# A change to a kernel

A Trainium2 kernel in raw Bass. Each change is traced through the code before it is run; then its result is given, and at the end why.

## The inputs

From the reference program:

~~~python
D_MODEL = 2048
BATCH = 1
SEQ = 256
DEPTH = 1
CHUNK = 64
Q_BLOCK = 128
D_MIX = D_MODEL
M_HEADS = 4
M_DV = D_MIX // 2 // M_HEADS
M_DQK = M_DV // 2
M_QK = 2 * M_HEADS * M_DQK
CONV_W = 4
A_HEADS = 4
A_DV = D_MIX // 2 // A_HEADS
A_DQK = A_DV // 2
D_FF = -(-8 * D_MODEL // (3 * 256)) * 256
RMS_EPS = 1e-6
NEG = -1e30
IN_SIZES = (M_QK, M_HEADS * M_DV, M_HEADS * M_DV, M_HEADS, M_HEADS,
            A_HEADS * 2 * A_DQK, A_HEADS * 2 * A_DQK, A_HEADS * A_DV)
N_IN = sum(IN_SIZES)
kernel_name = 'hymba_mlstm_diffattn_block'
_drawn_inputs = setup_inputs
def setup_inputs(seed: int = 0) -> dict:
    key = jax.random.key(seed)
    ks = jax.random.split(key, 20)
    f32 = jnp.float32
    def nrm(k, shape, scale):
        return jax.random.normal(k, shape, f32) * scale
    return {
        'x': nrm(ks[0], (BATCH, SEQ, D_MODEL), 1.0),
        'norm1_w': 1.0 + nrm(ks[1], (DEPTH, D_MODEL), 0.02),
        'w_in': nrm(ks[2], (DEPTH, D_MODEL, N_IN), D_MODEL ** -0.5),
        'conv_w': nrm(ks[3], (DEPTH, CONV_W, M_QK), CONV_W ** -0.5),
        'conv_b': nrm(ks[4], (DEPTH, M_QK), 0.02),
        'i_bias': nrm(ks[5], (DEPTH, M_HEADS), 0.1),
        'f_bias': jnp.linspace(3.0, 6.0, M_HEADS, dtype=f32)[None, :] + nrm(ks[6], (DEPTH, M_HEADS), 0.1),
        'm_norm_w': 1.0 + nrm(ks[7], (DEPTH, M_HEADS, M_DV), 0.02),
        'q_norm_w': 1.0 + nrm(ks[8], (DEPTH, A_DQK), 0.02),
        'k_norm_w': 1.0 + nrm(ks[9], (DEPTH, A_DQK), 0.02),
        'lambda_q1': nrm(ks[10], (DEPTH, A_DQK), 0.1),
        'lambda_k1': nrm(ks[11], (DEPTH, A_DQK), 0.1),
        'lambda_q2': nrm(ks[12], (DEPTH, A_DQK), 0.1),
        'lambda_k2': nrm(ks[13], (DEPTH, A_DQK), 0.1),
        'a_norm_w': 1.0 + nrm(ks[14], (DEPTH, A_HEADS, A_DV), 0.02),
        'w_out': nrm(ks[15], (DEPTH, D_MIX, D_MODEL), D_MIX ** -0.5),
        'norm2_w': 1.0 + nrm(ks[16], (DEPTH, D_MODEL), 0.02),
        'w_gate': nrm(ks[17], (DEPTH, D_MODEL, D_FF), D_MODEL ** -0.5),
        'w_up': nrm(ks[18], (DEPTH, D_MODEL, D_FF), D_MODEL ** -0.5),
        'w_down': nrm(ks[19], (DEPTH, D_FF, D_MODEL), D_FF ** -0.5),
    }
def setup_inputs(seed=0):
    import zlib
    import numpy as np
    out = dict(_drawn_inputs(seed))
    spreads = {}
    factors = {'conv_b': 8.0,
     'i_bias': 8.0,
     'm_norm_w': 8.0,
     'q_norm_w': 4.743,
     'k_norm_w': 4.469,
     'a_norm_w': 5.546,
     'norm2_w': 4.558}
    for name, (base, spread) in spreads.items():
        noise = np.random.default_rng([zlib.crc32(name.encode()), seed]).standard_normal(out[name].shape)
        drawn = base * np.exp(spread * noise) if base else spread * noise
        out[name] = __import__('jax').numpy.asarray(drawn.astype(out[name].dtype))
    for name, factor in factors.items():
        out[name] = (out[name] * factor).astype(out[name].dtype)
    return out
~~~

## The kernel

This version passes the check below. Parts that the changes do not touch are left out, as marked.

~~~python
import math
from collections import namedtuple
from contextlib import ExitStack
import numpy as np
import concourse.bass as bass
from concourse import mybir
F32 = mybir.dt.float32
F32R = mybir.dt.float32r
ALU = mybir.AluOpType
ACT = mybir.ActivationFunctionType
AX = mybir.AxisListType
P = 128
SEQ = 256
TT = SEQ // P
D = 2048
KT = D // P
D_FF = 5632
KF = D_FF // P
NG = 512
CH = 2 * NG
HEADS = 4
# ... lines 22 to 29 left out
SPLIT = 4
# ... lines 31 to 35 left out
IF_W = 16
GC = KT // 2
IN_CHUNKS = len(IN_COLS) * GC
OUT0 = IN_CHUNKS
OUT_GROUPS = D // NG
FF0 = OUT0 + OUT_GROUPS * GC
FF_SLICES = D_FF // NG
FF_CHUNKS = 2 * GC
DOWN0 = FF0 + FF_SLICES * FF_CHUNKS
CHUNKS = DOWN0 + 2 * KF
Step = namedtuple("Step", "kind index load part pair")
# ... lines 47 to 53 stand in the diff
E7, E5, E6, E3 = range(4)
def sum_place(k):
    m = k // 4
# ... lines 57 to 73 stand in the diff
                steps.append(Step(kind, count[kind], load, 0, 0))
                load += 1
            count[kind] += 1
    for p in range(2):
        starts.append(len(steps))
        k = 0
        while k < KF:
            if k in DOWN_PAIRS[p]:
                add_pair(k)
                k += 2
            else:
                steps.append(Step("one", k, load, 0, 0))
# ... lines 86 to 96 stand in the diff
R_N1, R_N2, R_MN, R_AN, R_CW, R_CB, R_QN, R_KN, R_LAM = 0, 16, 32, 40, 48, 80, 88, 89, 90
N_PAR = 94
AT_GATES, AT_GATE_TURN, AT_ROWS, AT_COLS = 10, 14, 18, 28
AT_SCORE = [39 + 5 * h for h in range(HEADS)]
AT_PT = [p + 4 for p in AT_SCORE]
AT_PV = [p + 5 for p in AT_SCORE]
AT_Y = [p + 7 for p in AT_SCORE]
AT_CONV = [GC * (G_MQ + 1) + 9, GC * (G_MK + 1) + 7]
# ... lines 105 to 108 left out
LAG = 3
def hybrid_block_kernel(nc, x, x_turned, params, gate_bias, gate_w, weights, out):
    ctx = ExitStack()
    with ctx:
        def sb(name, shape, dt=F32, stack=ctx, parts=P):
            return stack.enter_context(nc.sbuf_tensor(name, [parts] + shape, dt))
        def sem(name):
            return ctx.enter_context(nc.semaphore(name))
        res = sb("res", [TT, D])
        act_hi = sb("act_hi", [KT, SEQ], F32R)
        act_lo = sb("act_lo", [KT, SEQ], F32R)
# ... lines 120 to 122 left out
        stage = sb("stage", [TT, NG])
        scaled = sb("scaled", [TT, NG])
        gated = sb("gated", [TT, NG])
# ... lines 126 to 134 left out
        r2 = small[:, 24:26]
# ... lines 136 to 210 left out
        ff = ExitStack()
        hid_hi = sb("hid_hi", [KF, SEQ], F32R, ff)
        hid_lo = sb("hid_lo", [KF, SEQ], F32R, ff)
        third_hi = sb("third_hi", [NG], F32R, ff)
        third_lo = sb("third_lo", [NG], F32R, ff)
        sum_hi = hid_hi[:, KF - 4:KF, :].rearrange("p k s -> p (k s)")
        sum_lo = hid_lo[:, KF - 4:KF, :].rearrange("p k s -> p (k s)")
# ... lines 218 to 220 left out
        acc = [ctx.enter_context(nc.psum_tensor(f"acc{i}", [P, NG], F32)) for i in range(4)]
        aux = [ctx.enter_context(nc.psum_tensor(f"aux{i}", [P, NG], F32)) for i in range(4)]
        e_step = sem("e_step")
        e_summed = sem("e_summed")
        e_hi_done = sem("e_hi_done")
        e_lo_done = sem("e_lo_done")
        t13_ready = sem("t13_ready")
        t2_ready = sem("t2_ready")
        t4_ready = sem("t4_ready")
# ... lines 230 to 236 stand in the diff
        full_ready = sem("full_ready")
        down_e_step = sem("down_e_step")
        down_e_ready = sem("down_e_ready")
        down_e_hi = sem("down_e_hi")
        down_e_lo = sem("down_e_lo")
# ... lines 242 to 250 left out
        chunk_used = sem("chunk_used")
# ... lines 252 to 264 left out
        turned = sem("turned")
        scaled_ready = sem("scaled_ready")
        turn_hi = sem("turn_hi")
        turn_lo = sem("turn_lo")
# ... lines 269 to 323 left out
        x1_ready = sem("x1_ready")
        x1_squared = sem("x1_squared")
        x1_tot = sem("x1_tot")
        x1_root = sem("x1_root")
        r2_ready = sem("r2_ready")
        gate_act = sem("gate_act")
        hid_ready = sem("hid_ready")
        hid_turned = sem("hid_turned")
# ... lines 332 to 398 left out
        def _(pe):
            def chunk(n, slot, banks, kts, width, hi, lo, first, last, by_bank=False, is_first=False):
                pe.wait_ge(*((first_lo, 1) if is_first else (lo_done, n + 1)))
                for j in range(width):
                    for kk, k in enumerate(kts):
                        if is_first and kk:
                            pe.wait_ge(x_lo_done, 2)
                            pe.wait_ge(lo_done, 1)
                        cols = slice(NG * (kk * width + j), NG * (kk * width + j + 1))
                        for t in range(TT):
                            tok = slice(P * t, P * (t + 1))
                            bank = banks[t][j]
                            pe.matmul(bank[:], hi[:, k, tok], w_lo[:, slot, cols],
                                      start=first and kk == 0, stop=False)
                            pe.matmul(bank[:], lo[:, k, tok], w_hi[:, slot, cols], start=False, stop=False)
                            mm = pe.matmul(bank[:], hi[:, k, tok], w_hi[:, slot, cols], start=False,
                                           stop=last and kk == len(kts) - 1)
                            if by_bank:
                                mm.then_inc(bank_done, 1)
                if not by_bank:
                    mm.then_inc(chunk_used, 1)
            def turn(src, banks, done):
                for t in range(TT):
                    for b in range(4):
                        mm = pe.transpose(banks[t][:, P * b:P * (b + 1)], src[:, t, P * b:P * (b + 1)], ident[:])
                    mm.then_inc(done, 1)
# ... lines 425 to 489 left out
            def turn_mqk(j):
# ... lines 491 to 495 left out
                for b in range(HEADS):
                    for t in range(TT):
                        o = SEQ * (b % 2) + P * t
                        mm = pe.transpose(aux[b // 2][:, o:o + P], stage[:, t, P * b:P * (b + 1)], ident[:])
# ... lines 500 to 523 left out
            for n in range(IN_CHUNKS):
# ... lines 525 to 529 left out
                banks = acc[2 * (g % 2):2 * (g % 2) + 2]
# ... lines 531 to 564 left out
            for n in range(OUT0, FF0):
                g, c = divmod(n - OUT0, GC)
                if c == 0:
                    if g < 2:
                        pe.wait_ge(acc_free, len(IN_COLS) - 1 + g)
                    else:
                        pe.wait_ge(x1_ready, 2 * (g - 1))
                if g == 0 and c == 4:
                    pe.wait_ge(turn_lo, 2)
                if g == 0 and c == 6:
                    pe.wait_ge(turn_lo, 4)
                k = (2 * c + KT // 2) % KT
                banks = acc[2 * (g % 2):2 * (g % 2) + 2]
                chunk(n, n % SPLIT, [[b] for b in banks], (k, k + 1), 1, y_hi, y_lo, c == 0, c == GC - 1)
                if n == AT_MY[1]:
                    pe.wait_ge(stage_ready, 16)
                    pe.wait_ge(turn_lo, 2)
                    turn(stage, aux[0:2], turned)
                if g >= 1 and c == LAG:
# ... lines 584 to 605 stand in the diff
                pe.matmul(bank[:], lo, w_hi[:, slot, cols], start=False, stop=False)
                return pe.matmul(bank[:], hi, w_hi[:, slot, cols], start=False, stop=stop)
            def tile(k, t):
                tok = slice(P * t, P * (t + 1))
                return act_hi[:, k, tok], act_lo[:, k, tok]
            def summed(e, j):
                if j == 2:
                    return third_hi[:, P * e:P * (e + 1)], third_lo[:, P * e:P * (e + 1)]
                cols = slice(2 * P * e + P * j, 2 * P * e + P * (j + 1))
                return sum_hi[:, cols], sum_lo[:, cols]
            def ff_pair(i, n, j):
                q1, q5, q7, q6 = aux[2], aux[3], aux[0], aux[1]
                k, begin, end = PAIR_K[j], j == 0, j == N_PAIRS - 1
                pe.wait_ge(lo_done, n + 1)
# ... lines 620 to 629 stand in the diff
                three(acc[1], *tile(k + 1, 1), (n + 3) % SPLIT, 0, False, end)
                three(q6, *summed(E6, j), (n + 3) % SPLIT, 1, begin, end).then_inc(chunk_used, 1)
# ... lines 632 to 641 stand in the diff
                        banks = acc[0:2] if st.kind == "g" else acc[2:4]
# ... lines 643 to 664 stand in the diff
                return hid_hi[:, k, tok], hid_lo[:, k, tok]
            def hidden_sum(e, k):
                g, a = sum_place(k)
                o = 8 * P * g + 2 * P * e + P * a
                return down_hi[:, o:o + P], down_lo[:, o:o + P]
            def down_pair(p, n, k):
                banks = [[acc[0], aux[2], acc[1]], [acc[2], aux[0], acc[3]]][p]
                q1, q5, q7, q6 = [[acc[2], acc[3], aux[0], aux[1]], [acc[0], acc[1], aux[2], aux[3]]][p]
                begin, end = k == DOWN_PAIRS[p][0], k == DOWN_PAIRS[p][-1]
                if p == 0:
                    pe.wait_ge(hid_lo_done, 2 * FF_SLICES)
# ... lines 676 to 680 left out
                three(q1, *hidden_tile(k, 0), n % SPLIT, 0, begin, end).then_inc(chunk_used, 1)
                pe.wait_ge(lo_done, n + 2)
                three(banks[0], *hidden_tile(k + 1, 0), (n + 1) % SPLIT, 0, False, False)
                three(banks[1], *hidden_sum(E3, k), (n + 1) % SPLIT, 1, False, False).then_inc(chunk_used, 1)
                pe.wait_ge(lo_done, n + 3)
                three(q5, *hidden_sum(E5, k), (n + 2) % SPLIT, 0, begin, end)
                three(q7, *hidden_sum(E7, k), (n + 2) % SPLIT, 1, begin, end).then_inc(chunk_used, 1)
                pe.wait_ge(lo_done, n + 4)
                three(banks[2], *hidden_tile(k + 1, 1), (n + 3) % SPLIT, 0, False, False)
                three(q6, *hidden_sum(E6, k), (n + 3) % SPLIT, 1, begin, end).then_inc(chunk_used, 1)
            for p in range(2):
                banks = [[[acc[0], aux[2]], [acc[1], aux[3]]], [[acc[2], aux[0]], [acc[3], aux[1]]]][p]
                for n in range(DOWN_START[p], (DOWN_START + [len(PLAN)])[p + 1]):
# ... lines 694 to 701 stand in the diff
                        pe.wait_ge(hid_lo_done, 2 * (k // 4 + 1))
                    if p == 0 and k == KF - 4:
                        pe.wait_ge(hid_lo_done, 2 * FF_SLICES)
                    if st.kind == "pair" and st.part == 0:
                        down_pair(p, n, k)
                    if st.kind == "one":
                        chunk(n, n % SPLIT, banks, (k,), 2, hid_hi, hid_lo,
# ... lines 709 to 712 left out
        def _(act):
            steps = [0]
            def then(ins):
                steps[0] += 1
                ins.then_inc(act_step, 1)
                act.wait_ge(act_step, steps[0])
            def split_hi(n):
                st = PLAN[n]
                src, cols = st.load + (st.part in (1, 3)), slice(0, NG if st.kind == "pair" and st.part == 0 else CH)
                if st.part == 2:
                    act.wait_ge(t13_ready, st.pair + 1)
                elif st.part == 3:
                    act.wait_ge(t4_ready, st.pair + 1)
                else:
                    act.wait_ge(raw_landed[src % RAW], 16 * (src // RAW + 1))
                if n >= SPLIT:
                    act.wait_ge(chunk_used, n - (SPLIT - 1))
                act.activation(w_hi[:, n % SPLIT, cols], w_raw[:, src % RAW, cols], ACT.Copy).then_inc(hi_done, 1)
            def turned_hi(dst, j, t):
                act.wait_ge(scaled_ready, j)
                act.activation(dst, scaled[:, t, :].rearrange("p (k s) -> p k s", k=4),
                               ACT.Copy).then_inc(turn_hi, 1)
            act.dma_start(par[:], params).then_inc(par_landed, 16)
            def x_hi(b):
                act.wait_ge(xt_landed[b], 16)
                for k in range(xt_parts[b].start, xt_parts[b].stop):
                    act.activation(act_hi[:, k, :], xt[:, k, :], ACT.Copy,
                                   scale=par[:, R_N1 + k:R_N1 + k + 1]).then_inc(x_hi_done, 1)
# ... lines 741 to 747 left out
            def small_work(n):
# ... lines 749 to 763 left out
                if 1 <= g <= 4 and c == LAG - 1:
                    act.wait_ge(chunk_used, g * GC)
                    banks = acc[2 * ((g - 1) % 2):2 * ((g - 1) % 2) + 2]
# ... lines 767 to 779 left out
                if 5 <= g <= 10 and c == LAG - 1:
                    act.wait_ge(chunk_used, g * GC)
                    banks = acc[2 * ((g - 1) % 2):2 * ((g - 1) % 2) + 2]
                    for t in range(TT):
                        if g - 1 < G_MQ:
                            o = NG * (g - 1 - G_AV)
                            dst, src, done = av[:, t, o:o + NG], banks[t][:], av_ready
                        elif g - 1 < G_MV:
                            dst, src, done = stage[:, t, :], banks[t][:], stage_ready
                            act.wait_ge(*((qk_turned, 8) if g - 1 == G_MQ else (m_turned, 1)))
                        else:
                            o = 2 * (g - 1 - G_MV)
                            dst = mv[:, t, o:o + 2, 0:DV]
                            src, done = banks[t][:].rearrange("p (h d) -> p h d", h=2), mv_ready
# ... lines 794 to 804 left out
                for h in range(HEADS):
# ... lines 806 to 821 left out
                    if n == AT_PV[h] + 2:
# ... lines 823 to 831 left out
                        for t in range(TT):
                            s = act.activation(gated[:, t, DV:2 * DV], aux[3][:, DV * t:DV * (t + 1)], ACT.Copy,
                                               scale=y_f[:, t:t + 1])
# ... lines 835 to 840 left out
                if g in (G_MQ + 1, G_MK + 1) and c == 2 * LAG:
# ... lines 842 to 845 left out
                    for b in range(HEADS):
                        act.activation(conv[:, b, :], aux[b // 2][:, SEQ * (b % 2):SEQ * (b % 2 + 1)],
                                       ACT.Identity, bias=par[:, R_CB + 4 * j + b:R_CB + 4 * j + b + 1],
                                       scale=par[:, R_CW + 24 + 4 * j + b:R_CW + 24 + 4 * j + b + 1]
# ... lines 850 to 870 left out
                if n == AT_MPV[3] + LAG:
                    act.wait_ge(m_var, 1)
                    act.activation(m_root, m_v2, ACT.Sqrt, bias=eps, scale=1.0 / DV).then_inc(m_rooted, 1)
                if n in (AT_MY[0] - 1, AT_MY[1] - 1):
                    j = int(n > AT_MY[0])
                    act.wait_ge(chunk_used, (G_MO + j + 1) * GC)
                    if j:
                        act.wait_ge(stage_ready, 14)
                    for t in range(TT):
                        act.activation(gated[:, t, :], acc[2 * j + t][:], ACT.Sigmoid,
                                       scale=r1[:, t:t + 1]).then_inc(sig_done, 1)
# ... lines 882 to 885 left out
            def x1_squares(g):
                act.wait_ge(x1_ready, 2 * g + 2)
                for t in range(TT):
                    s = act.activation(gated[:, t, :], res[:, t, NG * g:NG * (g + 1)], ACT.Square,
                                       accum_out=ss_x1[:, t, g:g + 1])
                s.then_inc(x1_squared, 1)
            def x1_hi(g):
                for t in range(TT):
                    turned_hi(act_hi[:, 4 * g:4 * g + 4, P * t:P * (t + 1)], 5 + 2 * g + t, t)
            def hidden_hi(i):
                for t in range(TT):
# ... lines 897 to 912 stand in the diff
            act.activation(gated[:, 0, 0:1], stage[:, 0, 0:1], ACT.Copy)
            act.wait_ge(par_landed, 16)
            act.wait_ge(xt_landed[0], 16)
            for k in range(2):
                act.activation(act_hi[:, k, :], xt[:, k, :], ACT.Copy,
                               scale=par[:, R_N1 + k:R_N1 + k + 1]).then_inc(x_hi_done, 1)
                if k == 0:
                    act.wait_ge(first_landed, 16)
                    act.activation(w_hi[:, 0, 0:NG], w_raw[:, 0, 0:NG], ACT.Copy).then_inc(first_hi, 1)
                else:
                    act.wait_ge(raw_landed[0], 16)
                    act.activation(w_hi[:, 0, NG:CH], w_raw[:, 0, NG:CH], ACT.Copy).then_inc(hi_done, 1)
            for n in range(FF0):
                if n:
                    split_hi(n)
                small_work(n)
                if n > OUT0 + GC and (n - OUT0) % GC == LAG - 1:
# ... lines 930 to 967 stand in the diff
                split_hi(n)
                if c == 2 * LAG:
                    hidden_hi(FF_SLICES)
                if c - 2 in SUM_AT and DOWN_PAIRS[0]:
                    g = SUM_AT.index(c - 2)
                    act.wait_ge(down_e_ready, g + 1)
                    act.wait_ge(chunk_used, DOWN_START[0])
                    act.activation(down_hi[:, 8 * P * g:8 * P * (g + 1)], gated[:].rearrange("p a n -> p (a n)"),
                                   ACT.Copy).then_inc(down_e_hi, 1)
                for p in range(2):
                    if DOWN_PAIRS[p] and n == DOWN_PAIR_END[p] + 4:
                        act.wait_ge(chunk_used, DOWN_PAIR_END[p] + 1)
# ... lines 980 to 982 left out
                        act.activation(gated[:, 0, :], (acc[0] if p else acc[2])[:], ACT.Copy).then_inc(down_q1, 1)
        @block.vector
        def _(dve):
            steps = [0]
            def then(*instructions):
# ... lines 988 to 990 left out
                dve.wait_ge(dve_step, steps[0])
            def split_lo(n):
                st = PLAN[n]
                src, cols = st.load + (st.part in (1, 3)), slice(0, NG if st.kind == "pair" and st.part == 0 else CH)
                dve.wait_ge(hi_done, n + 1)
                dve.tensor_tensor(w_lo[:, n % SPLIT, cols], w_raw[:, src % RAW, cols],
                                  w_hi[:, n % SPLIT, cols].bitcast(F32), ALU.subtract).then_inc(lo_done, 1)
                if st.kind == "pair" and st.part < 2:
                    weight_sums(n, st)
            def weight_sums(n, st):
# ... lines 1001 to 1003 left out
                if st.part == 0:
                    dve.wait_ge(raw_landed[a + 1], 16 * (st.load // RAW + 1))
# ... lines 1006 to 1035 left out
            def small_work(n):
# ... lines 1037 to 1207 left out
                if n in (AT_MY[0] - 1, AT_MY[1] - 1):
                    j = int(n > AT_MY[0])
                    if j:
                        dve.wait_ge(turned, 2)
# ... lines 1212 to 1235 left out
            def x1_group(g):
                dve.wait_ge(chunk_used, OUT0 + (g + 1) * GC)
                for t in range(TT):
                    r = res[:, t, NG * g:NG * (g + 1)]
                    dve.tensor_tensor(r, r, acc[2 * (g % 2) + t][:], ALU.add).then_inc(x1_ready, 1)
            def x1_block(g):
                weighted(aux[0:2], R_N2 + 4 * g)
                weighted_lo(act_hi[:, 4 * g:4 * g + 4, :], act_lo[:, 4 * g:4 * g + 4, :])
# ... lines 1244 to 1254 stand in the diff
                for t in range(TT):
                    dve.wait_ge(hid_hi_done, 2 * i + t - 1)
# ... lines 1257 to 1262 stand in the diff
                    dve.wait_ge(par_landed, 16)
                    for k in range(2):
                        dve.wait_ge(x_hi_done, k + 1)
                        dve.scalar_tensor_tensor(out=act_lo[:, k, :], in0=xt[:, k, :],
                                                 scalar=par[:, R_N1 + k:R_N1 + k + 1],
                                                 in1=act_hi[:, k, :].bitcast(F32), op0=ALU.mult,
                                                 op1=ALU.subtract).then_inc(x_lo_done, 1)
                        half = slice(NG * k, NG * (k + 1))
                        dve.wait_ge(*((first_hi, 1) if k == 0 else (hi_done, 1)))
                        dve.tensor_tensor(w_lo[:, 0, half], w_raw[:, 0, half], w_hi[:, 0, half].bitcast(F32),
                                          ALU.subtract).then_inc(first_lo if k == 0 else lo_done, 1)
                else:
                    split_lo(n)
                small_work(n)
                free_group(n)
                if n > OUT0 + GC and (n - OUT0) % GC == LAG - 1:
# ... lines 1279 to 1356 stand in the diff
                    dve.wait_ge(down_e_lo, g)
                parts = [h[:].bitcast(F32).rearrange("p (m f) s -> p m (f s)", f=4)[:, SUM_BLOCKS[g], NG:CH]
                         for h in (hid_hi, hid_lo)]
                dve.wait_ge(hid_lo_done, 2 * FF_SLICES - 2)
                dve.tensor_tensor(scaled[:], parts[0], parts[1], ALU.add).then_inc(full_ready, 1)
            def hidden_sums(g):
                of = scaled[:].rearrange("p a (h t s) -> p a h t s", h=2, t=2)
                e = gated[:].rearrange("p b (e a s) -> p (b e) a s", e=2, a=2)
# ... lines 1365 to 1367 left out
            def hidden_sums_lo(g):
                dve.wait_ge(down_e_hi, g + 1)
                dve.tensor_tensor(down_lo[:, 8 * P * g:8 * P * (g + 1)], gated[:].rearrange("p a n -> p (a n)"),
                                  down_hi[:, 8 * P * g:8 * P * (g + 1)].bitcast(F32),
                                  ALU.subtract).then_inc(down_e_lo, 1)
            def down_products(p, part):
# ... lines 1374 to 1376 left out
                of = [[res[:, t, CH * p + NG * j:CH * p + NG * (j + 1)] for j in range(2)] for t in range(TT)]
                if part == 0:
                    dve.wait_ge(down_q1, p + 1)
                    dve.tensor_tensor(stage[:, 0, :], q6[:], gated[:, 0, :], ALU.subtract).then_inc(down_step, 1)
                    dve.tensor_tensor(of[0][0], of[0][0], q1[:], ALU.add).then_inc(down_step, 1)
                    dve.wait_ge(down_step, o + 1)
                    dve.tensor_tensor(stage[:, 1, :], q7[:], stage[:, 0, :], ALU.subtract).then_inc(down_step, 1)
                    dve.tensor_tensor(gated[:, 1, :], q5[:], stage[:, 0, :], ALU.add).then_inc(down_step, 1)
                else:
                    dve.wait_ge(down_step, o + 4)
                    dve.tensor_tensor(of[1][0], of[1][0], stage[:, 1, :], ALU.add).then_inc(down_step, 1)
                    dve.tensor_tensor(of[0][1], of[0][1], gated[:, 1, :], ALU.add).then_inc(down_step, 1)
                    dve.tensor_tensor(scaled[:, 0, :], gated[:, 1, :], q7[:], ALU.subtract).then_inc(down_step, 1)
                    dve.wait_ge(down_step, o + 7)
                    dve.tensor_tensor(of[1][1], of[1][1], scaled[:, 0, :], ALU.add).then_inc(down_step, 1)
            def output(p):
                banks = [[acc[0], acc[1], aux[2], aux[3]], [acc[2], acc[3], aux[0], aux[1]]][p]
                for j in range(4):
                    if p:
                        dve.wait_ge(bank_done, j + 1)
                    else:
                        dve.wait_ge(chunk_used, DOWN_START[1])
# ... lines 1399 to 1402 left out
                    dve.tensor_tensor(r, r, banks[j][:], ALU.add).then_inc(out_ready, 1)
# ... lines 1404 to 1423 left out
def _chunks(w, cols, k0=0):
    groups = [np.roll(w[:, c:c + NG].reshape(GC, 2, P, NG), -(k0 // 2), axis=0) for c in cols]
    return np.stack(groups).transpose(0, 1, 3, 2, 4).reshape(-1, P, CH)
def kernel(**inputs):
    import concourse.bacc as bacc
    from concourse.bass_utils import run_bass_kernel_spmd
    a = {name: np.asarray(v)[0] for name, v in inputs.items() if name != "x"}
# ... lines 1431 to 1450 stand in the diff
    data = {
        "x": x,
        "x_turned": x[0].T.reshape(KT, P, SEQ).transpose(1, 0, 2),
        "params": np.concatenate(rows).T,
        "gate_bias": np.stack([a["i_bias"], a["f_bias"]], axis=1),
        "gate_w": w_in[:, C_IF:C_IF + 8].reshape(KT, P, 8).transpose(1, 0, 2),
# ... lines 1457 to 1460 left out
    for name, v in data.items():
        v = np.ascontiguousarray(v)
        arrays[f"in_{name}"] = v
        args.append(nc.dram_tensor(f"in_{name}", v.shape, mybir.dt.from_np(v.dtype), kind="ExternalInput").ap())
    args.append(nc.dram_tensor("out_0", (1, SEQ, D), F32, kind="ExternalOutput").ap())
# ... lines 1466 to 1468 left out
~~~

## The check

Each version is built for the chip and then run in the instruction-level simulator with its race detector on. The run must end, and the outputs must be finite and agree with the reference within bounds. A version can fail by a data race, a semaphore race, a deadlock, NaN or inf, wrong values, a read of memory that it has not written, or a refusal by the build. The simulator fills memory that was never written with NaN and refuses most reads of bytes that still belong to an earlier tile.

## Change 1, to the kernel above

~~~diff
--- before.py
+++ after.py
@@ -47,7 +47,9 @@
 SLICE_ORDER = "ggggPguPuPuuu"
 HALF = SLICE_ORDER.count("g")
 N_PAIRS = SLICE_ORDER.count("P")
-PAIR_K = [12, 14, 10][:N_PAIRS]
+PAIR_K = (8, 10, 6)
+PLAIN_K = [k for k in range(0, KT, 2) if k not in PAIR_K]
+FIRST_ORDER = "ggguuPgPgPuuu"
 DOWN_PAIRS = ((18, 22, 26, 30, 34), (6, 10, 14, 18, 22, 26, 30, 34))
 SUM_BLOCKS = (slice(4, 6), slice(6, 8), slice(3, 9, 5), slice(1, 3))
 SUM_AT = (5, 9, 13, 17)
@@ -57,17 +59,17 @@
     g = next(g for g in range(4) if m in range(*SUM_BLOCKS[g].indices(KF // 4)))
     return g, list(range(*SUM_BLOCKS[g].indices(KF // 4))).index(m)
 def plan():
-    steps = [Step("one", n, n, 0, 0) for n in range(FF0 + FF_CHUNKS)]
-    load, pair, starts = FF0 + FF_CHUNKS, 0, []
+    steps = [Step("one", n, n, 0, 0) for n in range(FF0)]
+    load, pair, starts = FF0, 0, []
     def add_pair(index):
         nonlocal load, pair
         for part in range(4):
             steps.append(Step("pair", index, load, part, pair))
         load, pair = load + 2, pair + 1
-    for i in range(1, FF_SLICES):
+    for i in range(FF_SLICES):
         starts.append(len(steps))
         count = {"g": 0, "u": 0, "P": 0}
-        for kind in SLICE_ORDER:
+        for kind in SLICE_ORDER if i else FIRST_ORDER:
             if kind == "P":
                 add_pair(count["P"])
             else:
@@ -86,11 +88,10 @@
                 load, k = load + 1, k + 1
     return steps, starts
 PLAN, STARTS = plan()
-SLICE_START = [FF0] + STARTS[:FF_SLICES - 1]
-DOWN_START = STARTS[FF_SLICES - 1:]
+SLICE_START, DOWN_START = STARTS[:FF_SLICES], STARTS[FF_SLICES:]
 STEPS = SLICE_START[2] - SLICE_START[1]
 LAST_USE = {st.load + (st.part == 3): n for n, st in enumerate(PLAN) if st.kind != "pair" or st.part >= 2}
-PAIR_END = max(c for c in range(STEPS) if PLAN[SLICE_START[1] + c].kind == "pair")
+PAIR_END = [max(c for c in range(STEPS) if PLAN[n + c].kind in ("pair", "g")) for n in SLICE_START]
 EVAC_AT = 20
 DOWN_PAIR_END = [max([n for n in range(DOWN_START[p], len(PLAN)) if PLAN[n].kind == "pair"
                       and (p or n < DOWN_START[1])], default=0) for p in range(2)]
@@ -230,7 +231,7 @@
         q1_copied = sem("q1_copied")
         pre_ready = sem("pre_ready")
         evac_step = sem("evac_step")
-        third_full = sem("third_full")
+        third_ready = sem("third_ready")
         third_step = sem("third_step")
         third_hi_done = sem("third_hi_done")
         third_lo_done = sem("third_lo_done")
@@ -584,22 +585,6 @@
                     pe.wait_ge(x1_ready, 2 * g)
                     pe.wait_ge(turn_lo, 2 + 2 * g)
                     turn(res[:, :, NG * (g - 1):NG * g], aux[0:2], turned)
-            def first_slice():
-                for c in range(FF_CHUNKS):
-                    if c == 0:
-                        pe.wait_ge(x1_ready, 6)
-                    if c == GC:
-                        pe.wait_ge(x1_ready, 8)
-                    if c in (0, 2, 4, 6):
-                        pe.wait_ge(turn_lo, 6 + c)
-                    banks = acc[0:2] if c < GC else acc[2:4]
-                    k = 2 * (c % GC)
-                    chunk(FF0 + c, c % SPLIT, [[b] for b in banks], (k, k + 1), 1, act_hi, act_lo,
-                          c % GC == 0, c % GC == GC - 1)
-                    if c == LAG:
-                        pe.wait_ge(x1_ready, 8)
-                        pe.wait_ge(turn_lo, 10)
-                        turn(res[:, :, NG * 3:NG * 4], aux[0:2], turned)
             def three(bank, hi, lo, slot, half, start, stop):
                 cols = slice(NG * half, NG * (half + 1))
                 pe.matmul(bank[:], hi, w_lo[:, slot, cols], start=start, stop=False)
@@ -620,10 +605,12 @@
                 three(q1, *tile(k, 0), n % SPLIT, 0, begin, end).then_inc(chunk_used, 1)
                 pe.wait_ge(lo_done, n + 2)
                 three(acc[0], *tile(k + 1, 0), (n + 1) % SPLIT, 0, False, end)
-                three(acc[2], *summed(E3, j), (n + 1) % SPLIT, 1, begin, False).then_inc(chunk_used, 1)
+                three(acc[2], *summed(E3, j), (n + 1) % SPLIT, 1, begin and i > 0, False).then_inc(chunk_used, 1)
                 pe.wait_ge(lo_done, n + 3)
-                if begin:
+                if begin and i:
                     pe.wait_ge(hid_lo_done, 2 * i)
+                if begin and not i:
+                    pe.wait_ge(turn_lo, 12)
                 three(q5, *summed(E5, j), (n + 2) % SPLIT, 0, begin, end)
                 three(q7, *summed(E7, j), (n + 2) % SPLIT, 1, begin, end).then_inc(chunk_used, 1)
                 pe.wait_ge(lo_done, n + 4)
@@ -632,10 +619,18 @@
             def ff_slice(i):
                 for n in range(SLICE_START[i], SLICE_START[i] + STEPS):
                     st = PLAN[n]
-                    if n == SLICE_START[i]:
-                        pe.wait_ge(gate_act, 2)
-                        if i >= 2:
-                            pe.wait_ge(pre_ready, 2 * (i - 1))
+                    c = n - SLICE_START[i]
+                    if c == 0:
+                        pe.wait_ge(*((pre_ready, 2 * i) if i else (x1_ready, 6)))
+                    if i == 0 and c == 3:
+                        pe.wait_ge(x1_ready, 8)
+                        pe.wait_ge(turn_lo, 10)
+                        turn(res[:, :, NG * 3:NG * 4], aux[0:2], turned)
+                    if i == 0 and c == FIRST_ORDER.index("P"):
+                        pe.wait_ge(e_lo_done, 1)
+                        pe.wait_ge(third_lo_done, 1)
+                    if i == 0 and st.kind in ("g", "u"):
+                        pe.wait_ge(turn_lo, 6 + 2 * (PLAIN_K[st.index] // 4))
                     if st.kind == "pair" and st.part == 0:
                         ff_pair(i, n, st.index)
                     if st.kind in ("g", "u"):
@@ -643,22 +638,17 @@
                         pe.wait_ge(lo_done, n + 1)
                         for kk in range(2):
                             for t in range(TT):
-                                begin = st.index == 0 and kk == 0 and (st.kind == "g" or t == 1)
+                                begin = st.index == 0 and kk == 0 and (i == 0 or st.kind == "g" or t == 1)
                                 end = st.index == HALF - 1 and kk == 1 and st.kind == "u"
-                                mm = three(banks[t], *tile(2 * st.index + kk, t), n % SPLIT, kk, begin, end)
+                                mm = three(banks[t], *tile(PLAIN_K[st.index] + kk, t), n % SPLIT, kk, begin, end)
                         mm.then_inc(chunk_used, 1)
-                    if n == SLICE_START[i] + 1:
+                    if i and c == 1:
                         turn_hidden(i)
             def turn_hidden(i):
                 pe.wait_ge(hid_ready, i * 2)
                 pe.wait_ge(hid_lo_done, i * 2 - 2)
                 turn(stage, aux[0:2], hid_turned)
-            first_slice()
-            pe.wait_ge(turn_lo, 12)
-            pe.wait_ge(e_lo_done, 1)
-            if N_PAIRS == 3:
-                pe.wait_ge(third_lo_done, 1)
-            for i in range(1, FF_SLICES):
+            for i in range(FF_SLICES):
                 ff_slice(i)
             def hidden_tile(k, t):
                 tok = slice(P * t, P * (t + 1))
@@ -694,8 +684,8 @@
                     st = PLAN[n]
                     k = st.index
                     if p == 0 and k == 0:
-                        pe.wait_ge(pre_ready, 2 * FF_SLICES - 2)
-                        pe.wait_ge(evac_step, 6 * FF_SLICES - 4)
+                        pe.wait_ge(pre_ready, 2 * FF_SLICES)
+                        pe.wait_ge(evac_step, 6 * FF_SLICES - 2)
                     if p == 1 and k == 0 and DOWN_PAIRS[0]:
                         pe.wait_ge(down_step, 8)
                     if p == 0 and k < KF - 4 and k % 4 == 0:
@@ -897,16 +887,13 @@
                     act.wait_ge(hid_turned, i * 2 + (t - 1))
                     act.activation(hid_hi[:, 4 * i - 4:4 * i, P * t:P * (t + 1)],
                                    aux[t][:].rearrange("p (k s) -> p k s", k=4), ACT.Copy).then_inc(hid_hi_done, 1)
-            def first_gate():
-                act.wait_ge(chunk_used, FF0 + GC)
-                if N_PAIRS == 3:
-                    act.wait_ge(third_lo_done, 1)
+            def gate(i):
+                if i:
+                    act.wait_ge(hid_ready, 2 * i)
+                else:
+                    act.wait_ge(r2_ready, 1)
                 for t in range(TT):
-                    act.activation(gated[:, t, :], acc[t][:], ACT.Silu, scale=r2[:, t:t + 1]).then_inc(gate_act, 1)
-            def gate(i):
-                act.wait_ge(hid_ready, 2 * i)
-                for t in range(TT):
-                    act.wait_ge(pre_ready, 2 * i + (t - 1))
+                    act.wait_ge(pre_ready, 2 * i + t + 1)
                     act.activation(gated[:, t, :], scaled[:, t, :], ACT.Silu,
                                    scale=r2[:, t:t + 1]).then_inc(gate_act, 1)
             act.wait_ge(warm_ready, 1)
@@ -930,38 +917,31 @@
                     x1_squares((n - OUT0) // GC - 1)
                 if n > OUT0 + GC and (n - OUT0) % GC == 2 * LAG:
                     x1_hi((n - OUT0) // GC - 1)
-            def first_slice():
-                for c in range(FF_CHUNKS):
-                    split_hi(FF0 + c)
-                    if c == LAG + 2 and N_PAIRS == 3:
-                        act.wait_ge(third_step, 4)
-                        act.activation(third_hi[:], gated[:, 1, :], ACT.Copy).then_inc(third_hi_done, 1)
-                    if c == LAG - 1:
+                if n == OUT0 + 2 * GC + 2 * LAG + 1:
+                    act.wait_ge(third_ready, 1)
+                    act.activation(third_hi[:], stage[:, 0, :], ACT.Copy).then_inc(third_hi_done, 1)
+                if n == OUT0 + 3 * GC + 2 * LAG + 1:
+                    act.wait_ge(e_summed, 1)
+                    act.activation(sum_hi, stage[:].rearrange("p a n -> p (a n)"), ACT.Copy).then_inc(e_hi_done, 1)
+            def ff_slice(i):
+                for c in range(STEPS):
+                    split_hi(SLICE_START[i] + c)
+                    if c == 4 and i:
+                        hidden_hi(i)
+                    if c == LAG - 1 and not i:
                         x1_squares(3)
-                    if c == 2 * LAG:
+                    if c == 2 * LAG and not i:
                         x1_hi(3)
                         act.wait_ge(x1_tot, 1)
                         act.activation(root, tot, ACT.Sqrt, bias=eps, scale=1.0 / D).then_inc(x1_root, 1)
-                    if c == GC + LAG - 1:
-                        act.wait_ge(r2_ready, 1)
-                        first_gate()
-                    if c == GC + LAG:
-                        act.wait_ge(e_summed, 1)
-                        act.activation(sum_hi, stage[:].rearrange("p a n -> p (a n)"),
-                                       ACT.Copy).then_inc(e_hi_done, 1)
-            def ff_slice(i):
-                for c in range(STEPS):
-                    split_hi(SLICE_START[i] + c)
-                    if c == 4:
-                        hidden_hi(i)
                     if c == EVAC_AT:
-                        act.wait_ge(chunk_used, SLICE_START[i] + PAIR_END + 1)
-                        act.wait_ge(hid_ready, 2 * i)
+                        act.wait_ge(chunk_used, SLICE_START[i] + PAIR_END[i] + 1)
+                        if i:
+                            act.wait_ge(hid_ready, 2 * i)
                         act.activation(gated[:, 1, :], aux[2][:], ACT.Copy).then_inc(q1_copied, 1)
                     if c == STEPS - 1:
                         gate(i)
-            first_slice()
-            for i in range(1, FF_SLICES):
+            for i in range(FF_SLICES):
                 ff_slice(i)
             for n in range(DOWN_START[0], len(PLAN)):
                 c = n - DOWN_START[0]
@@ -1244,11 +1224,11 @@
             def hidden(i):
                 dve.wait_ge(chunk_used, (SLICE_START + DOWN_START)[i])
                 dve.wait_ge(gate_act, 2 * i)
-                dve.wait_ge(evac_step, 6 * i - 4)
+                dve.wait_ge(evac_step, 6 * i - 2)
                 for t in range(TT):
                     dve.tensor_tensor(stage[:, t, :], acc[2 + t][:], stage[:, t, :], ALU.add).then_inc(evac_step, 1)
                 for t in range(TT):
-                    dve.wait_ge(evac_step, 6 * i - 3 + t)
+                    dve.wait_ge(evac_step, 6 * i - 1 + t)
                     dve.scalar_tensor_tensor(out=stage[:, t, :], in0=stage[:, t, :], scalar=r2[:, t:t + 1],
                                              in1=gated[:, t, :], op0=ALU.mult, op1=ALU.mult).then_inc(hid_ready, 1)
             def hidden_lo(i):
@@ -1257,6 +1237,24 @@
                     ks, tok = slice(4 * i - 4, 4 * i), slice(P * t, P * (t + 1))
                     dve.tensor_tensor(hid_lo[:, ks, tok], aux[t][:].rearrange("p (k s) -> p k s", k=4),
                                       hid_hi[:, ks, tok].bitcast(F32), ALU.subtract).then_inc(hid_lo_done, 1)
+            def block_sums(of, e, done, step):
+                dve.tensor_tensor(e[E7], of[0][0], of[0][1], ALU.subtract).then_inc(done, 1)
+                dve.tensor_tensor(e[E5], of[0][1], of[1][1], ALU.subtract).then_inc(done, 1)
+                dve.wait_ge(done, step + 1)
+                dve.tensor_tensor(e[E6], e[E7], of[1][1], ALU.add).then_inc(done, 1)
+                dve.wait_ge(done, step + 3)
+                return dve.tensor_tensor(e[E3], of[1][0], e[E6], ALU.subtract)
+            def x1_sums(g):
+                turned_x = scaled[:].rearrange("p t (j h s) -> p t j h s", j=2, h=2)
+                if g == 1:
+                    e = stage[:, 0, :].rearrange("p (e s) -> p e s", e=4)
+                    block_sums([[turned_x[:, t, 1, h, :] for t in range(TT)] for h in range(2)],
+                               [e[:, m, :] for m in range(4)], third_step, 0).then_inc(third_ready, 1)
+                if g == 2:
+                    e = stage[:].rearrange("p a (e j s) -> p (a e) j s", e=2, j=2)
+                    dve.wait_ge(third_lo_done, 1)
+                    block_sums([[turned_x[:, t, :, h, :] for t in range(TT)] for h in range(2)],
+                               [e[:, m] for m in range(4)], e_step, 0).then_inc(e_summed, 1)
             for n in range(FF0):
                 if n == 0:
                     dve.memset(stage[:, 0, 0:SEQ], 0.0).then_inc(warm_ready, 1)
@@ -1279,78 +1277,52 @@
                     x1_group((n - OUT0) // GC - 1)
                 if n > OUT0 + GC and (n - OUT0) % GC == 2 * LAG:
                     x1_block((n - OUT0) // GC - 1)
-            def block_sums(of, e, done, step):
-                dve.tensor_tensor(e[E7], of[0][0], of[0][1], ALU.subtract).then_inc(done, 1)
-                dve.tensor_tensor(e[E5], of[0][1], of[1][1], ALU.subtract).then_inc(done, 1)
-                dve.wait_ge(done, step + 1)
-                dve.tensor_tensor(e[E6], e[E7], of[1][1], ALU.add).then_inc(done, 1)
-                dve.wait_ge(done, step + 3)
-                return dve.tensor_tensor(e[E3], of[1][0], e[E6], ALU.subtract)
-            def first_slice():
-                turned_x = scaled[:].rearrange("p t (j h s) -> p t j h s", j=2, h=2)
-                e = stage[:].rearrange("p a (e j s) -> p (a e) j s", e=2, j=2)
-                third = gated[:, 0, :].rearrange("p (h t s) -> p h t s", h=2, t=2)
-                third_e = gated[:, 1, :].rearrange("p (e s) -> p e s", e=4)
-                for c in range(FF_CHUNKS):
-                    split_lo(FF0 + c)
-                    if c == LAG - 1:
+                    x1_sums((n - OUT0) // GC - 1)
+                if n == OUT0 + 3 * GC - 1:
+                    dve.wait_ge(third_hi_done, 1)
+                    dve.tensor_tensor(third_lo[:], stage[:, 0, :], third_hi[:].bitcast(F32),
+                                      ALU.subtract).then_inc(third_lo_done, 1)
+            def ff_slice(i):
+                for c in range(STEPS):
+                    split_lo(SLICE_START[i] + c)
+                    if c == 1 and not i:
+                        dve.wait_ge(e_hi_done, 1)
+                        dve.tensor_tensor(sum_lo, stage[:].rearrange("p a n -> p (a n)"),
+                                          sum_hi.bitcast(F32), ALU.subtract).then_inc(e_lo_done, 1)
+                    if c == LAG - 1 and not i:
                         x1_group(3)
-                    if c == LAG and N_PAIRS == 3:
-                        dve.wait_ge(x1_squared, 4)
-                        dve.wait_ge(turn_lo, 10)
-                        dve.tensor_tensor(gated[:, 0, :], act_hi[:, 10:12, :].bitcast(F32).rearrange("p k s -> p (k s)"),
-                                          act_lo[:, 10:12, :].bitcast(F32).rearrange("p k s -> p (k s)"),
-                                          ALU.add).then_inc(third_full, 1)
-                        dve.wait_ge(third_full, 1)
-                        block_sums([[third[:, h, t, :] for t in range(TT)] for h in range(2)],
-                                   [third_e[:, m, :] for m in range(4)], third_step, 0).then_inc(third_step, 1)
-                    if c == LAG + 3 and N_PAIRS == 3:
-                        dve.wait_ge(third_hi_done, 1)
-                        dve.tensor_tensor(third_lo[:], gated[:, 1, :], third_hi[:].bitcast(F32),
-                                          ALU.subtract).then_inc(third_lo_done, 1)
-                    if c == 2 * LAG:
+                    if c == 2 * LAG and not i:
                         x1_block(3)
                         dve.wait_ge(x1_squared, 4)
                         dve.tensor_reduce(tot, ss_x1, AX.X, ALU.add).then_inc(x1_tot, 1)
                         dve.wait_ge(x1_root, 1)
                         dve.reciprocal(r2, root).then_inc(r2_ready, 1)
                         dve.wait_ge(r2_ready, 1)
-                    if c == GC:
-                        block_sums([[turned_x[:, t, :, h, :] for t in range(TT)] for h in range(2)],
-                                   [e[:, m] for m in range(4)], e_step, 0).then_inc(e_summed, 1)
-                    if c == GC + LAG + 1:
-                        dve.wait_ge(e_hi_done, 1)
-                        dve.tensor_tensor(sum_lo, stage[:].rearrange("p a n -> p (a n)"),
-                                          sum_hi.bitcast(F32), ALU.subtract).then_inc(e_lo_done, 1)
-                        dve.wait_ge(e_lo_done, 1)
-                        for t in range(TT):
-                            dve.memset(stage[:, t, :], 0.0).then_inc(evac_step, 1)
-            def ff_slice(i):
-                for c in range(STEPS):
-                    split_lo(SLICE_START[i] + c)
-                    if c == LAG - 1:
+                    if c == LAG - 1 and i:
                         hidden(i)
-                    if c == 4:
+                    if c == 4 and i:
                         hidden_lo(i)
                     if c == EVAC_AT:
-                        dve.wait_ge(q1_copied, i)
-                        dve.wait_ge(hid_turned, 2 * i)
+                        dve.wait_ge(q1_copied, i + 1)
+                        if i:
+                            dve.wait_ge(hid_turned, 2 * i)
+                        else:
+                            dve.wait_ge(e_lo_done, 1)
                         dve.tensor_tensor(stage[:, 1, :], aux[1][:], gated[:, 1, :],
                                           ALU.subtract).then_inc(evac_step, 1)
                         dve.tensor_tensor(scaled[:, 0, :], acc[0][:], gated[:, 1, :], ALU.add).then_inc(pre_ready, 1)
-                        dve.wait_ge(evac_step, 6 * i - 1)
-                        dve.wait_ge(pre_ready, 2 * i - 1)
+                        dve.wait_ge(evac_step, 6 * i + 1)
+                        dve.wait_ge(pre_ready, 2 * i + 1)
                         dve.tensor_tensor(gated[:, 1, :], aux[0][:], stage[:, 1, :],
                                           ALU.subtract).then_inc(evac_step, 1)
-                        dve.wait_ge(evac_step, 6 * i)
+                        dve.wait_ge(evac_step, 6 * i + 2)
                         dve.tensor_tensor(scaled[:, 1, :], acc[1][:], gated[:, 1, :], ALU.add).then_inc(pre_ready, 1)
                     if c == EVAC_AT + 1:
                         dve.tensor_tensor(stage[:, 0, :], aux[3][:], stage[:, 1, :], ALU.add).then_inc(evac_step, 1)
-                        dve.wait_ge(evac_step, 6 * i + 1)
+                        dve.wait_ge(evac_step, 6 * i + 3)
                         dve.tensor_tensor(stage[:, 1, :], stage[:, 0, :], aux[0][:],
                                           ALU.subtract).then_inc(evac_step, 1)
-            first_slice()
-            for i in range(1, FF_SLICES):
+            for i in range(FF_SLICES):
                 ff_slice(i)
             def hidden_full(g):
                 if g:
@@ -1431,20 +1403,20 @@
     x = np.ascontiguousarray(inputs["x"])
     w_in = a["w_in"]
     ff = [_chunks(a[name], range(0, D_FF, NG)).reshape(FF_SLICES, GC, P, CH) for name in ("w_gate", "w_up")]
-    pairs = np.concatenate([f[:, HALF:].reshape(FF_SLICES, N_PAIRS, P, 2, NG) for f in ff], axis=-1)
-    pairs = pairs.transpose(0, 1, 3, 2, 4)
-    count, slices = {"g": 0, "u": 0, "P": 0}, []
-    for kind in SLICE_ORDER:
-        j = count[kind]
-        if kind == "P":
-            slices += [pairs[1:, PAIR_K[j] // 2 - HALF, b] for b in range(2)]
-        else:
-            slices.append(ff["gu".index(kind)][1:, j])
-        count[kind] += 1
-    slices = np.stack(slices, axis=1)
+    pairs = np.concatenate([f.reshape(FF_SLICES, GC, P, 2, NG) for f in ff], axis=-1).transpose(0, 1, 3, 2, 4)
+    slices = []
+    for i in range(FF_SLICES):
+        count = {"g": 0, "u": 0, "P": 0}
+        for kind in SLICE_ORDER if i else FIRST_ORDER:
+            j = count[kind]
+            if kind == "P":
+                slices += [pairs[i, PAIR_K[j] // 2, b] for b in range(2)]
+            else:
+                slices.append(ff["gu".index(kind)][i, PLAIN_K[j] // 2])
+            count[kind] += 1
     down = a["w_down"].reshape(KF, P, 2, CH).transpose(2, 0, 1, 3).reshape(-1, P, CH)
     weights = np.concatenate([_chunks(w_in, IN_COLS), _chunks(a["w_out"], range(0, D, NG), KT // 2),
-                              ff[0][0], ff[1][0], slices.reshape(-1, P, CH), down])
+                              np.stack(slices), down])
     rows = [a[name].reshape(-1, P) for name in ("norm1_w", "norm2_w", "m_norm_w", "a_norm_w", "conv_w", "conv_b",
                                                 "q_norm_w", "k_norm_w", "lambda_q1", "lambda_q2", "lambda_k1",
                                                 "lambda_k2")]
~~~

### Trace

1. Hunks, in order.
- Constants: `PAIR_K=(8,10,6)`, `PLAIN_K`, `FIRST_ORDER`.
- `plan()`: slice 0 becomes 22 steps with pairs. `SLICE_START`, `DOWN_START` and the list `PAIR_END` follow.
- Semaphore `third_full` becomes `third_ready`.
- PE: `first_slice` removed. `ff_pair` and `ff_slice` take i = 0 (acc, aux, `turn_lo`, `x1_ready`, `pre_ready`). Down waits move to 22 and 64.
- ACT: `first_gate` removed, `gate(i)` renumbered. `third_hi` is written at OUT0+23 and `sum_hi` at OUT0+31.
- DVE: `block_sums` and `x1_sums` run in the OUT loop on `stage` and `scaled`. `third_lo` is written at OUT0+23, `sum_lo` at c = 1. Evacuation counts are shifted and the `stage` memsets go.
- Host: weights are packed per slice.

2. Plan by hand. `PLAIN_K=[0,2,4,12,14]`. Slice 0: g at c=0,1,2; u at 3,4; P0 at 5–8; g at 9; P1 at 10–13; g at 14; P2 at 15–18; u at 19–21. Other slices: g 0–3, P0 4–7, g 8, u 9, P1 10–13, u 14, P2 15–18, u 19–21. Each has 5 g, 5 u and 3 P, so STEPS is 22 and `PAIR_END` is 18 everywhere. Each slice has 16 loads, so the total is unchanged. `STARTS` has 11 + 2 entries, which the new slicing splits correctly.

3. Could a pair's two loads wrap the raw ring? `raw_landed[a + 1]` with `st.load // RAW` needs no wrap. RAW is left out. Old slices have pairs at load offsets 4, 8 and 11; slice 0 now has 5, 8 and 11. A ring of 8 with FF0 a multiple of 8 gives a = 5, 0, 3, none at the last place. A ring of 4 would already break offset 11. No wrap appears.

4. Host order. `pairs[i, PAIR_K[j] // 2, b]` is (P, CH) with gate then up columns, and `ff[...][i, PLAIN_K[j] // 2]` is (P, CH). The stack has 176 entries in plan order. The device uses `tile(PLAIN_K[st.index] + kk, t)` and `PAIR_K[j]`, which match.

5. Sums. `x1_sums(g)` runs at OUT0+14, +22 and +30 for g = 0, 1, 2. For g=1 `scaled` holds blocks 4–7, and j=1 selects 6,7, which is `PAIR_K[2]`. For g=2 j selects 8,9 and 10,11, pairs 0 and 1. Flat places are e*256+j*128 for `sum` and e*128 for `third`, exactly as `summed` reads. `block_sums` increments `done` three times and its waits are 1 and 3; the last result increments `third_ready` or `e_summed`.

6. Is `stage` free at OUT0+22? The last PE read is the transpose at AT_MY[1], in OUT group 0 or before. `x1_group(0)` waits `chunk_used, OUT0 + GC`, and by the Trainium skill's TensorE page matmuls complete in program order, so that read is over. x1_sums(2) waits `third_lo_done`, which follows `third_hi_done`. Both readers of `stage[:, 0]` are closed.

7. Is `scaled` overwritten early? x1_block(2) follows `wait_ge(third_hi_done, 1)` at OUT0+23, and that follows `third_ready`. x1_block(3) at c=6 follows `e_hi_done` at c=1. Closed.

8. `third_hi` and `sum_hi` belong to the stack `ff`, opened after left-out phase buffers, and may share bytes with some of them. They are now written while OUT matmuls still read `y_hi`/`y_lo`; formerly `third_hi` was written at FF0+5. At OUT0+23 `split_hi` guarantees only `chunk_used >= OUT0+20`. Does `y_hi` or `y_lo` lie under these ranges? They sit 40 KiB into `hid_hi`, and at the end of the 92 KiB region for `third_*`. The y allocation is left out, so this stays open. `sum_lo` at c=1 is also before `chunk_used` FF0 is waited on by DVE. Other attention buffers would have been finished with by OUT group 0.

9. PE slice 0. c=0 waits `x1_ready, 6`, so acc[0:2] is evacuated. g at k=0,2,4 waits `turn_lo` 6,6,8. Before c=3 comes `x1_ready, 8`, which frees acc[2:4], then `turn_lo, 10`, which frees aux[0:2] for the transpose. DVE supplies x1_group(3) after split_lo of c=2, needing `chunk_used` FF0 only, so no cycle. Before c=5 `e_lo_done` and `third_lo_done` are awaited; DVE does the former at c=1, after ACT's OUT0+31. c=7 waits `turn_lo, 12` before aux[3] and aux[0] are written; `tile` of k=8..11 needs 10, already held.

10. Can c=6 and 7 deadlock? DVE x1_block(3), after split_lo(6), needs the transpose issued before c=3 and ACT's x1_hi(3). ACT reaches it after split_hi(6), which needs `chunk_used` FF0+3, that is, chunks c≤2. ACT then waits `x1_tot`; DVE produces it after `x1_squared`, from ACT's c=2. `x1_root` returns to DVE. None needs chunk 7. Closed.

11. PSUM starts. In slice 0 u0 starts both acc[2] and acc[3] through `i == 0`, and E3 passes `begin and i > 0`, False, so acc[2] is not cleared. acc[0] starts at g0; pairs add with start False. g at 9 and 14 precede P2, whose `end` stops acc[0] and acc[1].

12. Evacuation, i=0. ACT waits for chunks through c=18, copies aux[2] into `gated[:, 1]`, `q1_copied` 1. DVE waits `e_lo_done`, then evac 1, pre 1, evac 2, pre 2 and at c=21 evac 3 and 4. hidden(1) waits 4, raises to 6, waits 5 and 6. Slice 1 waits 7, 8, 9. After slice 10 evac is 64 and pre 22, the down waits. PE at slice i waits pre 2i, so acc[0:2] is read out; aux[3], aux[0] and aux[1] are guarded by hid_lo_done 2i and hid_ready.

13. `gated` and gate. `x1_squares(3)` writes `gated` before `x1_tot` returns to ACT, ordered before the q1 copy. gate(0) waits `pre_ready` 1 and 2; pre 2 is the DVE instruction that reads `gated[:, 1]`, so the Silu write is ordered. gate_act reaches 2 for hidden(1) and 22 at the end. `r2` is awaited on both engines.

14. `stage` is now filled by evacuation in slice 0, so dropping the memsets leaves nothing unwritten: hidden(1) reads stage after evac 4. The formula is that of later slices, with the plain acc terms added.

15. Weighing. Counts, indices, PSUM starts and hand-offs all close. The riskiest new access is the earlier write to `third_*` and `sum_*` against `y_hi`/`y_lo`; its allocation lines are left out, and a data race there is the main alternative. Nothing printed shows an overlap, and the written pieces are at the tails. The forecast is a pass, with that reservation.

Verdict before the run: it passes the check (chance of passing: 70 in 100).

### Result

The version passed the check.

## Why change 1 passed

A near version failed with a data race:

~~~text
PsumBankConflict: PSUM bank conflict (core 0): DVE READ(acc0) and the earlier PE WRITE(acc0) both use PSUM bank 0, partitions 0-31, and nothing orders them: the earlier instruction is PE instruction #1915 and engine DVE is only synchronized with PE instructions through #1906.
Prior Instruction I-3063 :  PE Matmult out=[dt.float32@acc0_set:[[512, 128], [1, 512]]] in=[dt.float32r@w_hi_set+3584:[[4096, 128], [1, 512]], dt.float32r@act_hi_set+3840:[[4096, 128], [1, 128]]] start_tensor_calc=False stop_tensor_calc=True tile_size=(128, 128) tile_position=(0, 0) 
[cut]
~~~

From that version to this one:

~~~diff
--- before.py
+++ after.py
@@ -50,5 +50,5 @@
 PAIR_K = (8, 10, 6)
 PLAIN_K = [k for k in range(0, KT, 2) if k not in PAIR_K]
-FIRST_ORDER = "ggguuPuPgPguu"
+FIRST_ORDER = "ggguuPgPgPuuu"
 DOWN_PAIRS = ((18, 22, 26, 30, 34), (6, 10, 14, 18, 22, 26, 30, 34))
 SUM_BLOCKS = (slice(4, 6), slice(6, 8), slice(3, 9, 5), slice(1, 3))
@@ -92,5 +92,5 @@
 STEPS = SLICE_START[2] - SLICE_START[1]
 LAST_USE = {st.load + (st.part == 3): n for n, st in enumerate(PLAN) if st.kind != "pair" or st.part >= 2}
-PAIR_END = [max(c for c in range(STEPS) if PLAN[n + c].kind == "pair") for n in SLICE_START]
+PAIR_END = [max(c for c in range(STEPS) if PLAN[n + c].kind in ("pair", "g")) for n in SLICE_START]
 EVAC_AT = 20
 DOWN_PAIR_END = [max([n for n in range(DOWN_START[p], len(PLAN)) if PLAN[n].kind == "pair"
@@ -605,5 +605,5 @@
                 three(q1, *tile(k, 0), n % SPLIT, 0, begin, end).then_inc(chunk_used, 1)
                 pe.wait_ge(lo_done, n + 2)
-                three(acc[0], *tile(k + 1, 0), (n + 1) % SPLIT, 0, False, end and i > 0)
+                three(acc[0], *tile(k + 1, 0), (n + 1) % SPLIT, 0, False, end)
                 three(acc[2], *summed(E3, j), (n + 1) % SPLIT, 1, begin and i > 0, False).then_inc(chunk_used, 1)
                 pe.wait_ge(lo_done, n + 3)
@@ -615,5 +615,5 @@
                 three(q7, *summed(E7, j), (n + 2) % SPLIT, 1, begin, end).then_inc(chunk_used, 1)
                 pe.wait_ge(lo_done, n + 4)
-                three(acc[1], *tile(k + 1, 1), (n + 3) % SPLIT, 0, False, end and i > 0)
+                three(acc[1], *tile(k + 1, 1), (n + 3) % SPLIT, 0, False, end)
                 three(q6, *summed(E6, j), (n + 3) % SPLIT, 1, begin, end).then_inc(chunk_used, 1)
             def ff_slice(i):
@@ -640,5 +640,5 @@
                             for t in range(TT):
                                 begin = st.index == 0 and kk == 0 and (i == 0 or st.kind == "g" or t == 1)
-                                end = st.index == HALF - 1 and kk == 1 and (i == 0 or st.kind == "u")
+                                end = st.index == HALF - 1 and kk == 1 and st.kind == "u"
                                 mm = three(banks[t], *tile(PLAIN_K[st.index] + kk, t), n % SPLIT, kk, begin, end)
                         mm.then_inc(chunk_used, 1)
~~~

The weak place is the evacuation at `EVAC_AT`, where DVE reads acc[0] and acc[1]. Its order with PE comes from ACT: `act.wait_ge(chunk_used, SLICE_START[i] + PAIR_END[i] + 1)`, then `q1_copied`, on which DVE waits. With `PAIR_END` 18 this covers steps c = 0 to 18. In `"ggguuPgPgPuuu"` the last writes to these banks come from P2, at c = 16 for acc[0] and c = 18 for acc[1]. Steps 19 to 21 are u and write acc[2:4].

The near version's `"ggguuPuPgPguu"` puts the fifth g at c = 19, while its `PAIR_END` counted only `"pair"` and stayed 18. DVE's own chain was weaker: split_lo at c = 20 implies only chunks through c = 16. The message fits: slot 3 (offset 3584 = 3·1024 + 512) is 19 mod 4, and `act_hi+3840` is k = 15, token tile 0, the fifth g's second half. That matmul is the ninth of its chunk's twelve, and 1906 + 9 = 1915.

The new order alone would clear this; counting `"g"` leaves 18 here and would give 19 for the old order (not run). The rule is in the message and the Trainium skill's PSUM page: two engines on one bank and quadrant need an order.

The trace in hindsight. The forecast was right. Steps 2, 11 and 12 decide it: the plan by hand, "g at 9 and 14 precede P2", and ACT's wait "through c=18". They never say outright that steps 19 to 21 leave acc[0:2] alone, though step 2's plan shows it, and step 15 ranked another access as riskiest.

Step 8 rests on left-out allocation lines, with a guess that other attention buffers "would have been finished with". Step 3 rests on the unseen `RAW`, and step 6 on the unseen `AT_MY`. The pass settles for the simulator that no race was reported on the earlier `third_*` and `sum_*` writes; it does not settle them for a chip.

To carry over. When a change reorders steps that accumulate into a PSUM bank, list the last step writing each bank and check that the evacuation's wait count covers it, whatever kind of step it is.
